# A change to a kernel

A Trainium2 kernel in Tile. Each change is traced through the code before it is run; then its result is given, and at the end why.

## The reference

~~~python
import numpy as np
def setup_inputs():
    batch, heads, seq, dim = 8, 12, 512, 64
    return {
        "Q": np.random.randn(batch, heads, seq, dim).astype(np.float32),
        "K": np.random.randn(batch, heads, seq, dim).astype(np.float32),
        "V": np.random.randn(batch, heads, seq, dim).astype(np.float32),
    }
def reference(Q: np.ndarray, K: np.ndarray, V: np.ndarray) -> np.ndarray:
    Q_feat = np.maximum(0, Q)
    K_feat = np.maximum(0, K)
    KV = np.einsum('bhkd,bhkv->bhdv', K_feat, V)
    K_sum = np.sum(K_feat, axis=2)
    numerator = np.einsum('bhqd,bhdv->bhqv', Q_feat, KV)
    denominator = np.einsum('bhqd,bhd->bhq', Q_feat, K_sum)
    return (numerator / (denominator[:, :, :, None] + 1e-10)).astype(np.float32)
import numpy as _np_drawn
_drawn = setup_inputs
def setup_inputs():
    _np_drawn.random.seed(103631162)
    return _drawn()
~~~

## The kernel

This version passes the check below.

~~~python
from concourse import mybir
import concourse.bass as bass
import concourse.tile as tile
def kernel_body(
    tc: tile.TileContext,
    Q: bass.AP,
    K: bass.AP,
    V: bass.AP,
    out: bass.AP,
):
    nc = tc.nc
    B, H, S, D = Q.shape
    assert D == 64
    P = 128
    D1, D4 = D + 1, D + 4
    R = S * 4 // P
    RQ = 2 * R
    U = RQ // 2
    NO = B * H // 8
    assert NO * 8 == B * H and R == 16
    RING = 6
    NOUT = 11
    RUNS = (1,) * 11
    HEAD = 5
    fp32 = mybir.dt.float32
    bf16 = mybir.dt.bfloat16
    Act = mybir.ActivationFunctionType
    Alu = mybir.AluOpType
    PE, PL, VE, AC, SP = nc.tensor, nc.gpsimd, nc.vector, nc.scalar, nc.sync
    def view(X):
        return X.rearrange("b h s d -> (b h s d)").rearrange("(n p f) -> n p f", p=P, f=RQ * D)
    Qr, Kr, Vr, Or = view(Q), view(K), view(V), view(out)
    def sb(name, shape, dt):
        return nc.alloc_sbuf_tensor(name, shape, dt)[:]
    handles = []
    def sems(*names):
        new = [nc.alloc_semaphore(n) for n in names]
        handles.extend(new)
        return new
    ident = sb("ident", [P, P], bf16)
    ident32 = sb("ident32", [P, P], fp32)
    mask_k = sb("mask_k", [P, 2], fp32)
    mask_v = sb("mask_v", [P, 2], fp32)
    mask_h = sb("mask_h", [P, 8, 2], fp32)
    k_all = sb("k_all", [P, RING, RQ, D], bf16)
    v_all = sb("v_all", [P, RING, RQ, D], bf16)
    q_all = sb("q_all", [P, RING + 1, U * P], bf16)
    o_sb = [sb(f"o_sb{i}", [P, RQ, D], fp32) for i in range(NOUT)]
    k8, v8 = o_sb[0], o_sb[1]
    q_sb = sb("q_sb", [P, U, P], bf16)
    qt_sb = sb("qt_sb", [P, U, P], bf16)
    kf = [sb(f"kf{i}", [P, R, 2, D], bf16) for i in range(2)]
    vo_all = sb("vo", [P, 2, R, 2, D4], bf16)
    vo = [vo_all[:, i] for i in range(2)]
    kvd = sb("kvd", [P, 8, 2 * D1], bf16)
    ot = sb("ot", [P, U, 8, 16], fp32)
    own = sb("own", [P, U, 8, 2], fp32)
    den = sb("den", [P, RQ], fp32)
    rec = [sb(f"rec{i}", [P, RQ], fp32) for i in range(2)]
    ps_kv = nc.alloc_psum_tensor("ps_kv", [P, 2, 512], fp32)[:]
    ps_q = [nc.alloc_psum_tensor(f"ps_q{i}", [P, 512], fp32)[:] for i in range(2)]
    ps_o = [nc.alloc_psum_tensor(f"ps_o{i}", [P, 1024], fp32)[:] for i in range(2)]
    ps_den = ps_q[1][:, 0:256].rearrange("p (u h c) -> p u h c", u=U, h=8)
    ID, STG, PR0, PR1, DEN, NRM0, NRM1, DV = sems(
        "id", "stg", "pr0", "pr1", "den", "nrm0", "nrm1", "dv")
    VC, KVD, OT = sems("vc", "kvd", "ot")
    CQ0, CQ1, CK0, CK1, CB0, CB1, CD, CO0, CO1 = sems(
        "cq0", "cq1", "ck0", "ck1", "cb0", "cb1", "cd", "co0", "co1")
    landed = {}
    ALL, LAST = sems("all", "last")
    stored = [sems(f"st{o}")[0] if o + NOUT < NO else ALL if o < NO - 2 else LAST for o in range(NO)]
    def land(name):
        landed[name], = sems(name)
        return landed[name]
    PE.addr_align(256, offset=0, max_nops=0)
    with tc.tile_critical(no_gpsimd_drain=True):
        SP.dma_start(out=k8.rearrange("p r d -> p (r d)"), in_=Kr[0]).then_inc(land("k0"), 16)
        AC.dma_start(out=v8.rearrange("p r d -> p (r d)"), in_=Vr[0]).then_inc(land("v0"), 16)
    tc.close()
    tc.compile()
    PL.dma_start(out=q_all[:, RING], in_=Qr[0], single_packet=True).then_inc(land("q0"), 16)
    run_of = {0: 0}
    def slot(o):
        return (o - 1) % RING if o > 0 else RING
    def load(o, n):
        last, to = o + n - 1 - RING, slot(o)
        for X, tile_, c, freed in ((Kr, k_all, "k", PR1), (Vr, v_all, "v", VC), (Qr, q_all, "q", None)):
            if last > 0 and freed:
                PL.wait_ge(freed, last + 1)
            t = tile_ if c == "q" else tile_.rearrange("p n r d -> p n (r d)")
            PL.dma_start(out=t[:, to:to + n], in_=X[o:o + n].rearrange("n p f -> p n f"),
                         single_packet=True).then_inc(land(f"{c}{o}"), 16)
        for i in range(o, o + n):
            run_of[i] = o
    def store(eng, o):
        eng.wait_ge(NRM1, o + 2)
        kw = {"single_packet": True} if eng is PL else {}
        eng.dma_start(out=Or[o], in_=o_sb[(o + 2) % NOUT].rearrange("p r d -> p (r d)"), **kw).then_inc(stored[o], 16)
    PL.memset(ident, 0.0).then_inc(ID, 1)
    PL.wait_ge(ID, 1)
    PL.affine_select(out=ident, in_=ident, compare_op=Alu.not_equal, fill=1.0, base=0,
                     pattern=[[-1, P]], channel_multiplier=1).then_inc(ID, 1)
    o, done = 1, 0
    for n in RUNS:
        while done < o + n - 1 - RING - HEAD + 1:
            store(PL, done)
            done += 1
        load(o, n)
        o += n
    assert o == NO
    for i in range(done, NO - 2):
        store(PL, i)
    for i in range(NO - 2, NO):
        store(SP, i)
    seen = set()
    def arrived(eng, c, o):
        s = landed[f"{c}{run_of[o]}"]
        if (eng.engine, s.num) not in seen:
            seen.add((eng.engine, s.num))
            eng.wait_ge(s, 16)
    def back(j):
        for v in range(8):
            t = PE.transpose(ps_o[j][:, P * v:P * v + P], ot[:, 8 * j + v].rearrange("p h c -> p (h c)"), ident32)
        t.then_inc((CB0, CB1)[j], 1)
    def turn(i):
        PE.wait_ge(STG, i)
        for j in range(2):
            if j:
                PE.wait_ge(DEN, i)
            dst = ps_q[j].bitcast(bf16).rearrange("p (u f) -> p u f", u=U // 2)
            for u in range(U // 2):
                t = PE.transpose(dst[:, u], q_sb[:, j * (U // 2) + u], ident)
            t.then_inc((CQ0, CQ1)[j], 1)
        for g in range(2):
            if g == 0:
                PE.wait_ge(VC, i)
            PE.wait_ge((PR0, PR1)[g], i)
            for r in range(R):
                for half in range(2):
                    rows = slice(64 * half, 64 * half + 64)
                    t = PE.matmul(ps_kv[:, half, 0:2 * (D + 2)].rearrange("p (t d) -> p t d", t=2),
                                  kf[g][rows, r].rearrange("p s d -> p (s d)"), vo[g][rows, r, :, 1:D4 - 1],
                                  start=(g == 0 and r == 0), stop=(g == 1 and r == R - 1), skip_group_check=True)
            t.then_inc((CK0, CK1)[g], 1)
        PE.wait_ge(OT, i)
        back(0)
        back(1)
        PE.wait_ge(KVD, i)
        for u in range(U):
            t = PE.matmul(ps_den[:, u], qt_sb[:, u], kvd[:, :, 0:2 * D1:2 * D1 - 1],
                          start=True, stop=True, skip_group_check=True)
        t.then_inc(CD, 1)
        q = qt_sb.rearrange("p u (h c) -> p u h c", h=8)
        for j in range(2):
            PE.wait_ge((NRM0, NRM1)[j], i)
            ps = ps_o[j].rearrange("p (h u c) -> p h u c", h=4, u=U)
            for h in range(4):
                t = PE.matmul(ps[:, h], kvd[:, 4 * j + h, 1:2 * D + 1], q[:, :, 4 * j + h, :],
                              start=True, stop=True, skip_group_check=True)
            t.then_inc((CO0, CO1)[j], 1)
    with PE.Fori(1, NO + 2) as i:
        turn(i)
    def v_rows(o, g):
        rows = slice(R * g, R * g + R)
        return v_all[:, slot(o), rows] if o > 0 else v8[:, rows]
    def k_rows(o, g):
        rows = slice(R * g, R * g + R)
        return k_all[:, slot(o), rows] if o > 0 else k8[:, rows]
    def v_scalar(o):
        arrived(AC, "v", o)
        if o == 0:
            AC.wait_ge(ID, 5)
        AC.activation(vo[0][:, :, 1, 2:D + 2], v_rows(o, 0), Act.Copy, scale=mask_v[:, 1:2]).then_inc(VC, 1)
    v_scalar(0)
    for o in range(NO):
        for j in range(2):
            AC.wait_ge((CQ0, CQ1)[j], o + 1)
            AC.activation(qt_sb[:, j * (U // 2):(j + 1) * (U // 2)],
                          ps_q[j].bitcast(bf16).rearrange("p (u f) -> p u f", u=U // 2), Act.Relu)
        AC.wait_ge(CK1, o + 1)
        for s in range(2):
            for c in range(2):
                t = AC.copy(
                    kvd[64 * c:64 * c + 64, s::2, c * D1:c * D1 + D1].rearrange("p (g t) d -> p g t d", t=2),
                    ps_kv[64 * s:64 * s + 64, :, 0:2 * (D + 2)].rearrange(
                        "p g (t d) -> p g t d", t=2)[:, :, :, c:c + D1])
        t.then_inc(KVD, 1)
        if o + 1 < NO:
            v_scalar(o + 1)
        for j in range(2):
            AC.wait_ge((CO0, CO1)[j], o + 1)
            t = AC.copy(ot[:, :, 4 * j:4 * j + 4],
                        ps_o[j].rearrange("p (h u c) -> p u h c", h=4, u=U))
        t.then_inc(OT, 1)
    AC.wait_ge(KVD, NO)
    AC.wait_ge(VC, NO)
    AC.sem_inc(KVD, 1)
    AC.sem_inc(VC, 1)
    def prep(o, g):
        arrived(VE, "k", o)
        for s in range(2):
            VE.tensor_scalar(kf[g][:, :, s, :], k_rows(o, g), scalar1=0.0,
                             scalar2=mask_k[:, s:s + 1], op0=Alu.max, op1=Alu.mult)
        arrived(VE, "v", o)
        for t in range(1 + g):
            if t and o:
                VE.wait_ge(DV, 2 * o + DV0)
            x = VE.tensor_scalar(vo[g][:, :, t, 2:D + 2], v_rows(o, g), scalar1=mask_v[:, t:t + 1],
                                 scalar2=None, op0=Alu.mult)
        x.then_inc((PR0, PR1)[g], 1)
    def stage(o):
        arrived(VE, "q", o)
        VE.tensor_copy(q_sb.rearrange("p u f -> p (u f)"), q_all[:, slot(o)]).then_inc(STG, 1)
    def norm(o):
        dst = o_sb[(o + 2) % NOUT]
        if o >= NOUT:
            VE.wait_ge(stored[o - NOUT], 16)
        if o == NO - 1:
            VE.wait_ge(DV, 2 * o + 2 + DV0)
        if o == NOUT - 1:
            VE.wait_ge(VC, 1)
        for j in range(2):
            rs = slice(R * j, R * j + R)
            VE.wait_ge((CB0, CB1)[j], o + 2)
            VE.tensor_tensor(dst[:, rs], ps_o[j].rearrange("p (r d) -> p r d", d=D),
                             rec[o % 2][:, rs].unsqueeze(2).to_broadcast([P, R, D]),
                             op=Alu.mult).then_inc((NRM0, NRM1)[j], 1)
    def denominators(o):
        VE.wait_ge(CD, o + 1)
        VE.scalar_tensor_tensor(
            own.rearrange("p u h c -> p u (h c)"), ps_den.rearrange("p u h c -> p u (h c)"), 1e-10,
            mask_h.rearrange("p h c -> p (h c)").unsqueeze(1).to_broadcast([P, U, 16]),
            op0=Alu.add, op1=Alu.mult).then_inc(DEN, 1)
        VE.wait_ge(DEN, o + 2)
        VE.tensor_reduce(out=den.rearrange("p (u c) -> p u c", c=2), in_=own.rearrange("p u h c -> p u c h"),
                         op=Alu.add, axis=mybir.AxisListType.X).then_inc(DV, 1)
        VE.wait_ge(DV, 2 * o + 1 + DV0)
        VE.reciprocal(rec[o % 2], den).then_inc(DV, 1)
    VE.memset(kvd.rearrange("p h d -> p (h d)").bitcast(fp32), 0.0).then_inc(DEN, 1)
    VE.memset(ot.rearrange("p u h c -> p (u h c)"), 0.0).then_inc(OT, 1)
    VE.wait_ge(ID, 2)
    VE.tensor_copy(ident32, ident).then_inc(ID, 1)
    VE.wait_ge(ID, 3)
    VE.tensor_reduce(out=mask_v, in_=ident32.rearrange("p (a t b) -> p t a b", a=2, t=2),
                     op=Alu.add, axis=mybir.AxisListType.XY).then_inc(ID, 1)
    VE.tensor_reduce(out=mask_k, in_=ident32.rearrange("p (t s b) -> p s t b", t=4, s=2),
                     op=Alu.add, axis=mybir.AxisListType.XY).then_inc(NRM0, 1)
    VE.tensor_reduce(out=mask_h, in_=ident32.rearrange("p (h b) -> p h b", h=8).unsqueeze(2).to_broadcast([P, 8, 2, 16]),
                     op=Alu.add, axis=mybir.AxisListType.X).then_inc(NRM1, 1)
    VE.wait_ge(ID, 4)
    VE.tensor_copy(vo_all.rearrange("p g r t d -> p (g r) t d")[:, :, :, 1:D4 - 1][:, :, :, 0:D + 2:D1],
                   mask_v.unsqueeze(1).unsqueeze(3).to_broadcast([P, 2 * R, 2, 2])).then_inc(ID, 1)
    DV0 = 0
    VE.wait_ge(ID, 5)
    prep(0, 0)
    prep(0, 1)
    stage(0)
    for o in range(NO):
        if o + 1 < NO:
            VE.wait_ge(CK0, o + 1)
            prep(o + 1, 0)
            stage(o + 1)
        if o > 0:
            norm(o - 1)
        denominators(o)
        if o + 1 < NO:
            prep(o + 1, 1)
    for s in (STG, PR0, PR1):
        VE.wait_ge(s, NO)
        VE.sem_inc(s, 1)
    norm(NO - 1)
    SP.wait_ge(CO1, NO + 1)
    SP.wait_ge(ALL, 16 * (NOUT - 2))
    SP.wait_ge(LAST, 32)
    used = sorted(s.num for s in handles)
    assert used == list(range(used[0], used[-1] + 1))
    SP.sem_clear(range(used[0], used[-1] + 1))
_INS = ['Q', 'K', 'V']
_OUTS = [((8, 12, 512, 64), 'float32')]
def kernel(**inputs):
    import numpy as _np
    import concourse.bacc as _bacc
    import concourse.tile as _tile
    from concourse import mybir as _mybir
    from concourse.bass_utils import run_bass_kernel_spmd as _run
    nc = _bacc.Bacc("TRN2", target_bir_lowering=False, num_devices=1)
    arrays, args = {}, []
    for name in _INS:
        a = _np.ascontiguousarray(inputs[name])
        if a.dtype.kind in "iu":
            a = a.astype(_np.int64)
        arrays[f"in_{name}_dram"] = a
        args.append(nc.dram_tensor(f"in_{name}_dram", a.shape, _mybir.dt.from_np(a.dtype), kind="ExternalInput").ap())
    for i, (shape, dtype) in enumerate(_OUTS):
        dt = _mybir.dt.from_np(_np.dtype(dtype))
        args.append(nc.dram_tensor(f"out_{i}_dram", shape, dt, kind="ExternalOutput").ap())
    with _tile.TileContext(nc) as tc:
        kernel_body(tc, *args)
    r = _run(nc, [arrays], core_ids=[0])
    got = tuple(r.results[0][f"out_{i}_dram"] for i in range(len(_OUTS)))
    return got[0]
~~~

## The check

Each version is built for the chip and then run in the instruction-level simulator with its race detector on. The run must end, and the outputs must be finite and agree with the reference within bounds. A version can fail by a data race, a semaphore race, a deadlock, NaN or inf, wrong values, a read of memory that it has not written, or a refusal by the build. The simulator fills memory that was never written with NaN and refuses most reads of bytes that still belong to an earlier tile. Tile gives a tile its slot at its first write; tiles of one tag take their slots in the order in which the code first writes them, while other ready work may be reordered; a deadlock over slots is found when the kernel is built. The race detector takes semaphore waits and drains, with what follows from them, as order. Queue order serves between TensorE's matmuls and transposes, except in the row-tile case below; on another engine it does not order a compute instruction's write after an earlier compute instruction's read, whatever the distance. It also counts as data races, when nothing orders them, two engines on one PSUM bank and 32-partition quadrant, reads included; two matmuls from different row tiles of one tiling mode into one bank and quadrant; and two Pool instructions in which different Q7 cores both read or both write the same 16 partitions, the cores being counted from each operand's start partition. A wait on an engine's compute instruction covers its earlier compute instructions. Most reads of SBUF or PSUM bytes last written under another tensor's name are refused, padding included.

## Change 1, to the kernel above

~~~diff
--- before.py
+++ after.py
@@ -122,7 +122,7 @@
         for v in range(8):
             t = PE.transpose(ps_o[j][:, P * v:P * v + P], ot[:, 8 * j + v].rearrange("p h c -> p (h c)"), ident32)
         t.then_inc((CB0, CB1)[j], 1)
-    def turn(i):
+    def into(i):
         PE.wait_ge(STG, i)
         for j in range(2):
             if j:
@@ -142,6 +142,9 @@
                                   kf[g][rows, r].rearrange("p s d -> p (s d)"), vo[g][rows, r, :, 1:D4 - 1],
                                   start=(g == 0 and r == 0), stop=(g == 1 and r == R - 1), skip_group_check=True)
             t.then_inc((CK0, CK1)[g], 1)
+    def turn(i):
+        with PE.If(i < NO + 1):
+            into(i)
         PE.wait_ge(OT, i)
         back(0)
         back(1)
@@ -193,9 +196,8 @@
                         ps_o[j].rearrange("p (h u c) -> p u h c", h=4, u=U))
         t.then_inc(OT, 1)
     AC.wait_ge(KVD, NO)
-    AC.wait_ge(VC, NO)
+    AC.wait_ge(DEN, NO + 1)
     AC.sem_inc(KVD, 1)
-    AC.sem_inc(VC, 1)
     def prep(o, g):
         arrived(VE, "k", o)
         for s in range(2):
@@ -265,9 +267,6 @@
         denominators(o)
         if o + 1 < NO:
             prep(o + 1, 1)
-    for s in (STG, PR0, PR1):
-        VE.wait_ge(s, NO)
-        VE.sem_inc(s, 1)
     norm(NO - 1)
     SP.wait_ge(CO1, NO + 1)
     SP.wait_ge(ALL, 16 * (NOUT - 2))
~~~

### Trace

1. Hunks, in the diff's order.
 - `turn` becomes `into`: STG, DEN, VC and PR waits, transposes into ps_q, KV matmuls into ps_kv, CQ/CK increments.
 - A new `turn` puts `into(i)` under `PE.If(i < NO + 1)`; the OT wait, `back`, the ps_den matmuls and the ps_o matmuls stay outside.
 - AC's tail: the VC wait and increment go, and `AC.wait_ge(DEN, NO + 1)` precedes the KVD increment.
 - VE's tail: the waits and extra increments on STG, PR0 and PR1 go.
 - No tile, shape or semaphore is added.

2. Loop counts. B*H is 96, so NO = 12, and `PE.Fori(1, NO + 2)` gives i = 1..13. `i < 13` holds for 1..12 and fails at 13. Trip 1 still computes item 0, trip 7 item 6 and trip 12 item 11. Trip 13 now only transposes the last ot and runs two unused matmul groups.

3. Are counts still enough inside `into`? At i = 12 it needs STG 12 (stage(0) through stage(11)), PR0 and PR1 12 (prep of 12 items each), VC 12 (v_scalar of 12 items) and DEN 12 (one memset, then denominators 0..10). All are reached without the removed increments, and only trip 13 asked for a thirteenth STG, PR or VC.

4. Does a consumer need a thirteenth CQ or CK? AC waits `(CQ0, CQ1)[j], o + 1` and `CK1, o + 1`, at most 12; VE waits on CK0 to 11. SP waits on neither. Twelve increments suffice.

5. Could trip 13 hang? OT gets one memset increment and twelve from AC: 13. `back` then raises CB0 and CB1 to 13, which `norm(11)` awaits with `o + 2`. KVD gets twelve from the copies and one from the tail. NRM0 and NRM1 each start at 1 and gain twelve, so 13 arrives with norm(11). Then CO1 reaches 13 for SP.

6. Does AC's new wait close a cycle? DEN 13 is met by the scalar_tensor_tensor of denominators(11), behind `CD` 12. CD 12 comes in PE trip 12, before that trip's NRM waits. norm(10), needed at NRM 12, runs earlier on VE with CB 12 from trip 12's `back`. AC's last OT copies precede its tail and need CO 12 from trip 12. Nothing in this chain asks for KVD 13, so the wait closes.

7. Skipping `into(13)` also skips `PE.wait_ge(DEN, i)`, which guarded ps_q[1] from overwrite while VE reads ps_den. Can `PE.matmul(ps_den[:, u], ...)` of trip 13 meet denominators(11)'s read? PE first waits for KVD 13. The thirteenth increment follows `AC.wait_ge(DEN, NO + 1)`, hence the completion of that VE read. The PSUM page makes one bank and quadrant the hazard unit; here the chain DEN to AC to KVD to PE orders it. AC's Relu reads of ps_q[1] are covered too: AC waits for KVD 12, increments of later AC instructions.

8. Operands of that matmul: qt_sb and kvd were last written by AC for item 11, complete at KVD 12, and no later writer exists. The stale products are finite, and VE issues no further read of ps_den.

9. ps_o at trip 13: `back` overwrites both tensors. AC's reads for item 11 finish before OT 13. VE's norm(10) reads were awaited through NRM 12 in trip 12. After `back`, VE reads only behind CB 13, and PE rewrites each ps_o[j] behind NRM 13. Ordered.

10. Did VE's removed waits protect norm(11)? It writes o_sb[13 % 11 = 2] after stored[0], reads rec[1] after `DV` 24, and reads ps_o after CB 13. STG and PR concern q_sb, kf and vo, which norm does not touch. Closed by norm's own waits.

11. The semaphore clear. STG, PR and VC's twelfth increments are awaited by PE in trip 12, before CO1 13. AC's DEN wait precedes the KVD increment that PE awaits. VE's last DV wait precedes NRM1 13. CD's final increment is an earlier PE instruction than CO1's. DEN is raised by VE only and KVD by AC only, with the tail increment behind KVD 12, so no wait has rival increments. SP clears after all of them.

12. Is the branch legal? The predicate compares the loop register with a constant on the engine running the loop; the body contains only PE work and its waits. The exact acceptance of `PE.If` is in no printed line. The Trainium skill does not say either; this is residual risk of a build refusal.

13. Forecast: a pass. The riskiest access is trip 13's ps_den write, closed by `AC.wait_ge(DEN, NO + 1)` before `AC.sem_inc(KVD, 1)`. All useful trips keep their work, and the deleted increments served only the skipped trip.

Verdict before the run: it passes the check (chance of passing: 86 in 100).

### Result

The version passed the check.

## Why change 1 passed

A near version failed with a data race:

~~~text
PsumBankConflict: PSUM bank conflict (core 0): PE WRITE(ps_q1) and the earlier DVE READ(ps_q1) both use PSUM bank 3, partitions 0-31, and nothing orders them: the earlier instruction is DVE instruction #159 and engine PE is only synchronized with DVE instructions through #158.
[cut]
~~~

From that version to this one:

~~~diff
--- before.py
+++ after.py
@@ -197,7 +197,6 @@
         t.then_inc(OT, 1)
     AC.wait_ge(KVD, NO)
-    AC.wait_ge(VC, NO)
+    AC.wait_ge(DEN, NO + 1)
     AC.sem_inc(KVD, 1)
-    AC.sem_inc(VC, 1)
     def prep(o, g):
         arrived(VE, "k", o)
@@ -269,7 +268,4 @@
         if o + 1 < NO:
             prep(o + 1, 1)
-    for s in (STG, PR0, PR1):
-        VE.wait_ge(s, NO)
-        VE.sem_inc(s, 1)
     norm(NO - 1)
     SP.wait_ge(CO1, NO + 1)
~~~

The weak place is trip 13. `PE.If(i < NO + 1)` skips `into(13)`, and with it `PE.wait_ge(DEN, i)`, while `PE.matmul(ps_den[:, u], ...)` still writes `ps_q[1]`. The unconditional `turn` of the earlier passing kernel ran that wait for DEN 13.

Here `AC.wait_ge(DEN, NO + 1)` stands before `AC.sem_inc(KVD, 1)`. DEN reaches 13 only when the `scalar_tensor_tensor` of `denominators(11)` has finished reading `ps_den`. PE needs KVD 13 before its write, so the read is ordered through AC.

The near version had `AC.wait_ge(VC, NO)` there instead. VC counts AC's own activations, so KVD 13 said nothing about that VE read. Its message names a PE write and an earlier DVE read of `ps_q1`, with PE synchronized only through #158. Likely #159 is that `scalar_tensor_tensor` and #158 the last multiply of `norm(10)`, covered by NRM1 12.

The rule is the checker's and the PSUM page's: two engines on one bank and quadrant need an order, reads included. The removed increments on STG, PR0, PR1 and VC fed only `into(13)`. Neither version was run on a chip.

The trace in hindsight. Step 7 decided it: it saw that the skipped trip loses the DEN wait and followed DEN to AC to KVD to PE. Recounted: OT 13, KVD 13, DEN 13, DV 24 and o_sb[2] all agree with the code. Step 12 left `PE.If` open, since its acceptance rests on the builder; the pass settles that the build takes it and that trip 13 ends.

To carry over. When a branch skips part of a loop's last trip, list the waits inside the skipped part and check that each access left outside, such as a PSUM write to a bank another engine just read, is still ordered by a semaphore raised after that read.
